# Output and feed-forward phase: the low-part split of the weight blocks is divided differently between GpSimd and the Vector engine, and the Vector engine's stream for the second token half is reordered

A Trainium2 kernel in raw Bass, reviewed for correctness before it was run.

## The reference

~~~python
import jax, jax.numpy as jnp
from jax import lax
import numpy as np
D_MODEL = 1024
BATCH = 1
SEQ = 1024
DEPTH = 1
N_META = 16
EPS = 1e-6
MLA_HEADS = 8
Q_LORA_RANK = 384
KV_LORA_RANK = 256
QK_NOPE_DIM = 128
QK_ROPE_DIM = 64
V_HEAD_DIM = 128
MLA_WIDTH = MLA_HEADS * V_HEAD_DIM
ROPE_THETA = 10000.0
Q_BLOCK = 128
HGRN_KEY_DIM = 128
HGRN_HEADS = D_MODEL // HGRN_KEY_DIM
HGRN_VAL_DIM = D_MODEL // HGRN_HEADS
HGRN_K_WIDTH = HGRN_HEADS * HGRN_KEY_DIM
HGRN_V_WIDTH = HGRN_HEADS * HGRN_VAL_DIM
CHUNK = 64
SUB_CHUNK = 16
N_SUB = CHUNK // SUB_CHUNK
HGRN_PAD = CHUNK - N_META
D_FF = -(-8 * D_MODEL // (3 * 256)) * 256
IN_SIZES = [Q_LORA_RANK, KV_LORA_RANK, QK_ROPE_DIM,
            HGRN_K_WIDTH, HGRN_K_WIDTH, HGRN_K_WIDTH, HGRN_V_WIDTH, HGRN_V_WIDTH,
            D_MODEL, D_MODEL]
IN_WIDTH = int(sum(IN_SIZES))
IN_SPLIT = [int(v) for v in np.cumsum(IN_SIZES)[:-1]]
kernel_name = "hybrid_mla_hgrn2_gated_encoder"
def rms_norm(x, gain):
    xf = x.astype(jnp.float32)
    y = xf * lax.rsqrt(jnp.mean(xf * xf, axis=-1, keepdims=True) + EPS)
    return (y * gain.astype(jnp.float32)).astype(x.dtype)
def rope_tables(length):
    inv = ROPE_THETA ** (-jnp.arange(0, QK_ROPE_DIM, 2, dtype=jnp.float32) / QK_ROPE_DIM)
    ang = jnp.arange(length, dtype=jnp.float32)[:, None] * inv[None, :]
    return jnp.cos(ang), jnp.sin(ang)
def apply_rope(x, cos, sin):
    xf = x.astype(jnp.float32)
    x1, x2 = jnp.split(xf, 2, axis=-1)
    return jnp.concatenate([x1 * cos - x2 * sin, x2 * cos + x1 * sin], axis=-1).astype(x.dtype)
def mla(c_q, c_kv, k_rope_raw, g_cq, g_ckv, w_uq, w_ukv, cos, sin):
    B, L, _ = c_q.shape
    q = (rms_norm(c_q, g_cq) @ w_uq).reshape(B, L, MLA_HEADS, QK_NOPE_DIM + QK_ROPE_DIM)
    q_nope, q_rope = q[..., :QK_NOPE_DIM], q[..., QK_NOPE_DIM:]
    q_rope = apply_rope(q_rope, cos[:, None, :], sin[:, None, :])
    kv = (rms_norm(c_kv, g_ckv) @ w_ukv).reshape(B, L, MLA_HEADS, QK_NOPE_DIM + V_HEAD_DIM)
    k_nope, v = kv[..., :QK_NOPE_DIM], kv[..., QK_NOPE_DIM:]
    k_rope = apply_rope(k_rope_raw, cos, sin)
    scale = (QK_NOPE_DIM + QK_ROPE_DIM) ** -0.5
    def attend(qn, qr):
        s = (jnp.einsum('bqhd,bkhd->bhqk', qn, k_nope)
             + jnp.einsum('bqhr,bkr->bhqk', qr, k_rope)).astype(jnp.float32) * scale
        p = jax.nn.softmax(s, axis=-1).astype(v.dtype)
        return jnp.einsum('bhqk,bkhd->bqhd', p, v)
    o_meta = attend(q_nope[:, :N_META], q_rope[:, :N_META])
    n_blk = (L - N_META) // Q_BLOCK
    def blocks(t):
        return jnp.moveaxis(t[:, N_META:].reshape(B, n_blk, Q_BLOCK, *t.shape[2:]), 1, 0)
    o_real = lax.map(lambda a: attend(a[0], a[1]), (blocks(q_nope), blocks(q_rope)))
    o_real = jnp.moveaxis(o_real, 0, 1).reshape(B, L - N_META, MLA_HEADS, V_HEAD_DIM)
    return jnp.concatenate([o_meta, o_real], axis=1).reshape(B, L, MLA_WIDTH)
def gla_chunkwise(q, k, v, g):
    B, H, T, dk = q.shape
    dv = v.shape[-1]
    n = T // CHUNK
    def chunks(t):
        return jnp.moveaxis(t.reshape(B, H, n, CHUNK, t.shape[-1]), 2, 0)
    valid = (jnp.arange(CHUNK)[None, :] < (jnp.arange(N_SUB)[:, None] + 1) * SUB_CHUNK)[:, :, None]
    causal = jnp.tril(jnp.ones((CHUNK, CHUNK), dtype=bool))
    def step(S, inp):
        q_c, k_c, v_c, g_c = inp
        b = jnp.cumsum(g_c, axis=2)
        bs = b.reshape(B, H, N_SUB, SUB_CHUNK, dk)
        gs = g_c.reshape(B, H, N_SUB, SUB_CHUNK, dk)
        b_ref = bs[:, :, :, 0] - gs[:, :, :, 0]
        q_r = q_c.reshape(B, H, N_SUB, SUB_CHUNK, dk) * jnp.exp(bs - b_ref[:, :, :, None])
        expo = b_ref[:, :, :, None, :] - b[:, :, None, :, :]
        k_r = jnp.where(valid, k_c[:, :, None] * jnp.exp(jnp.where(valid, expo, 0.0)), 0.0)
        a = jnp.einsum('bhitd,bhisd->bhits', q_r, k_r).reshape(B, H, CHUNK, CHUNK)
        a = jnp.where(causal, a, 0.0)
        o = jnp.einsum('bhts,bhsv->bhtv', a, v_c) + jnp.einsum('bhtd,bhdv->bhtv', q_c * jnp.exp(b), S)
        b_last = b[:, :, -1:]
        S = jnp.exp(b_last)[:, :, 0, :, None] * S + jnp.einsum(
            'bhcd,bhcv->bhdv', k_c * jnp.exp(b_last - b), v_c)
        return S, o
    S0 = jnp.zeros((B, H, dk, dv), jnp.float32)
    _, o = lax.scan(step, S0, (chunks(q), chunks(k), chunks(v), chunks(g)))
    return jnp.moveaxis(o, 0, 2).reshape(B, H, T, dv)
def hgrn2(q_raw, f_fwd, f_bwd, i_raw, g_raw, lb, g_norm):
    B, L, _ = q_raw.shape
    pad = ((0, 0), (0, 0), (HGRN_PAD, 0), (0, 0))
    def heads(t, d):
        return jnp.pad(t.reshape(B, L, HGRN_HEADS, d).transpose(0, 2, 1, 3), pad)
    q = heads(jax.nn.silu(q_raw), HGRN_KEY_DIM)
    v = heads(i_raw, HGRN_VAL_DIM)
    def direction(f_logit, lb_d, flip):
        f = lb_d + (1.0 - lb_d) * jax.nn.sigmoid(f_logit.astype(jnp.float32))
        k = heads((1.0 - f).astype(q.dtype), HGRN_KEY_DIM)
        g = heads(jnp.log(f), HGRN_KEY_DIM)
        if flip:
            rev = lambda t: jnp.flip(t, axis=2)
            return rev(gla_chunkwise(rev(q), rev(k), rev(v), rev(g)))
        return gla_chunkwise(q, k, v, g)
    o = direction(f_fwd, lb[0], False) + direction(f_bwd, lb[1], True)
    o = rms_norm(o[:, :, HGRN_PAD:], g_norm)
    o = o.transpose(0, 2, 1, 3).reshape(B, L, HGRN_V_WIDTH).astype(q_raw.dtype)
    return o * jax.nn.silu(g_raw)
def setup_inputs(seed: int = 0) -> dict:
    key = jax.random.key(seed)
    ks = jax.random.split(key, 20)
    f32 = jnp.float32
    nrm = lambda k, shape, fan_in: jax.random.normal(k, shape, f32) * fan_in ** -0.5
    gain = lambda k, shape: 1.0 + 0.02 * jax.random.normal(k, shape, f32)
    return {
        "x": jax.random.normal(ks[0], (BATCH, SEQ, D_MODEL), f32),
        "meta_tokens": jax.random.normal(ks[1], (N_META, D_MODEL), f32),
        "g_mix_pre": gain(ks[2], (DEPTH, D_MODEL)),
        "w_in": nrm(ks[3], (DEPTH, D_MODEL, IN_WIDTH), D_MODEL),
        "g_cq": gain(ks[4], (DEPTH, Q_LORA_RANK)),
        "g_ckv": gain(ks[5], (DEPTH, KV_LORA_RANK)),
        "w_uq": nrm(ks[6], (DEPTH, Q_LORA_RANK, MLA_HEADS * (QK_NOPE_DIM + QK_ROPE_DIM)), Q_LORA_RANK),
        "w_ukv": nrm(ks[7], (DEPTH, KV_LORA_RANK, MLA_HEADS * (QK_NOPE_DIM + V_HEAD_DIM)), KV_LORA_RANK),
        "lb_logits": 0.1 * jax.random.normal(ks[8], (DEPTH + 1, 2, HGRN_K_WIDTH), f32),
        "g_hgrn": gain(ks[9], (DEPTH, HGRN_VAL_DIM)),
        "w_o": nrm(ks[10], (DEPTH, D_MODEL, D_MODEL), D_MODEL),
        "g_mix_post": gain(ks[11], (DEPTH, D_MODEL)),
        "g_ffn_pre": gain(ks[12], (DEPTH, D_MODEL)),
        "w_gate": nrm(ks[13], (DEPTH, D_MODEL, D_FF), D_MODEL),
        "w_up": nrm(ks[14], (DEPTH, D_MODEL, D_FF), D_MODEL),
        "w_down": nrm(ks[15], (DEPTH, D_FF, D_MODEL), D_FF),
        "g_ffn_post": gain(ks[16], (DEPTH, D_MODEL)),
    }
def reference(x, meta_tokens, g_mix_pre, w_in, g_cq, g_ckv, w_uq, w_ukv, lb_logits, g_hgrn,
              w_o, g_mix_post, g_ffn_pre, w_gate, w_up, w_down, g_ffn_post):
    B = x.shape[0]
    meta = jnp.broadcast_to(meta_tokens.astype(x.dtype)[None], (B, N_META, D_MODEL))
    h = jnp.concatenate([meta, x], axis=1)
    L = h.shape[1]
    cos, sin = rope_tables(L)
    lb_all = jnp.cumsum(jax.nn.softmax(lb_logits.astype(jnp.float32), axis=0), axis=0)
    for l in range(DEPTH):
        hn = rms_norm(h, g_mix_pre[l])
        proj = hn @ w_in[l]
        c_q, c_kv, k_rope, hq, hf_fwd, hf_bwd, hi, hg, gate_a, gate_h = jnp.split(proj, IN_SPLIT, axis=-1)
        a = mla(c_q, c_kv, k_rope, g_cq[l], g_ckv[l], w_uq[l], w_ukv[l], cos, sin)
        r = hgrn2(hq, hf_fwd, hf_bwd, hi, hg, lb_all[l], g_hgrn[l])
        mixed = jax.nn.sigmoid(gate_a) * a + jax.nn.sigmoid(gate_h) * r
        h = h + rms_norm(mixed @ w_o[l], g_mix_post[l])
        hn = rms_norm(h, g_ffn_pre[l])
        ff = (jax.nn.silu(hn @ w_gate[l]) * (hn @ w_up[l])) @ w_down[l]
        h = h + rms_norm(ff, g_ffn_post[l])
    return h[:, N_META:]
_drawn_inputs = setup_inputs
def setup_inputs(seed=0):
    import zlib
    import numpy as np
    out = dict(_drawn_inputs(seed))
    spreads = {}
    factors = {'meta_tokens': 2.798,
     'g_cq': 8.0,
     'g_ckv': 8.0,
     'lb_logits': 22.475,
     'g_hgrn': 25.128,
     'g_mix_post': 3.428,
     'g_ffn_pre': 3.474,
     'g_ffn_post': 17.473}
    for name, (base, spread) in spreads.items():
        noise = np.random.default_rng([zlib.crc32(name.encode()), seed]).standard_normal(out[name].shape)
        drawn = base * np.exp(spread * noise) if base else spread * noise
        out[name] = __import__('jax').numpy.asarray(drawn.astype(out[name].dtype))
    for name, factor in factors.items():
        out[name] = (out[name] * factor).astype(out[name].dtype)
    return out
~~~

## The kernel before

This version passed the check below.

Parts that the change does not touch are left out, as marked.

~~~python
from contextlib import ExitStack
import numpy as np
import concourse.bass as bass
from concourse import mybir
F32 = mybir.dt.float32
F32R = mybir.dt.float32r
U32 = mybir.dt.uint32
ACT = mybir.ActivationFunctionType
ALU = mybir.AluOpType
AX = mybir.AxisListType
P = 128
D = 1024
SEQ = 1024
META = 16
L = SEQ + META
ROW = 64
LP = -(-L // ROW) * ROW
RAW = -(-6 * L // ROW) * ROW
EPS = 1e-6
KT = D // P
HEADS = 8
Q_RANK, KV_RANK, ROPE = 384, 256, 64
QT, KVT = Q_RANK // P, KV_RANK // P
SM_SCALE = (P + ROPE) ** -0.5
D_FF = 2816
FT = D_FF // P
CH = 128
NCH = SEQ // CH
SUB = 32
QUARTER = D // 4
HALF = 512
GC = HALF // CH
TT = SEQ // P
CHUNKS2 = [(0, HALF), (HALF, HALF)]
CHUNKS3 = [(0, 384), (384, 384), (768, 272)]
IN_HGRN = ["ff", "fb", "q", "hg", "gh", "ga"]
# ... lines 37 to 57 left out
class Weights:
    def __init__(self, nc, t, sb):
        self.raw = sb("w_raw", [P, 2 * KT * P], F32)
        with ExitStack() as place:
            self.over_hi, self.over_lo = (place.enter_context(nc.sbuf_tensor(f"over_w_{n}", [P, 2 * KT * P], F32))
# ... lines 63 to 76 left out
def normalize_and_values(nc, t, hn_hi, hn_lo, weights):
    with ExitStack() as c:
        def sb(name, shape, dt=F32):
            return c.enter_context(nc.sbuf_tensor(name, shape, dt))
        X = sb("X", [P, KT, L])
# ... lines 82 to 90 left out
        UNITS = TT + 1
        SUMS = UNITS + 3
        token_rs = sb("token_rs", [P, 2 * UNITS])
        BANKS = 7
        bank = [c.enter_context(nc.psum_tensor(f"n_bank{i}", [P, HALF], F32)) for i in range(BANKS)]
        sum_bank = c.enter_context(nc.psum_tensor("n_sums", [P, HALF], F32))
# ... lines 97 to 109 left out
        PIECE = [slice(i * KT // 2, (i + 1) * KT // 2) for i in range(2)]
# ... lines 111 to 120 left out
        with nc.Block() as block:
# ... lines 122 to 305 left out
            def _(pe):
# ... lines 307 to 335 left out
                for n in range(BANKS, len(units)):
# ... lines 337 to 346 left out
                    if n >= UNITS + BANKS:
                        pe.wait_ge(v_copied, n + 1 - BANKS)
                    elif n >= UNITS + BANKS - 2:
                        pe.wait_ge(v_copied, n - BANKS + 1)
                    elif n >= UNITS:
                        pe.wait_ge(v_copied, n - UNITS + 1)
                    for k in range(KT):
# ... lines 354 to 357 left out
FWD, BWD = 0, 1
LATENTS = [("ckv", 0), ("cq", 0), ("cq", 1), ("cq", 2), ("ckv", 1), ("kr", 0)]
# ... lines 360 to 367 left out
OF_HEAD = Projections([CHUNKS3 if n == "ff" else CHUNKS2 for n in IN_HGRN], [0, 1, 2, 3] + [0, 1, 2] * 3)
OF_LATENTS = Projections([CHUNKS2 if n == "cq" else CHUNKS3 for n, _ in LATENTS], [0, 1, 2] * 5)
N_PROJ = OF_HEAD.after[-1]
def projections(p):
    return OF_LATENTS if p.j is None and p.base == HEADS else OF_HEAD
PE_STEPS = [(36, "turn", 0), (38, "turn", 1), (39, "updates", 0), (40, "turn", 2), (42, "updates", 1),
# ... lines 374 to 376 left out
ACT_STEPS = [("weight", 1), ("sigmoids", 0), ("chunk", 0), ("chunk", 1), ("weight", 2), ("ends_exp", 0),
# ... lines 378 to 382 left out
DVE_STEPS = [("weight", 1), ("queries", 0), ("keys", 0), ("gates", 0), ("sums", 0), ("ends_subtract", 0),
# ... lines 384 to 393 left out
def hgrn_heads(nc, t, hn_hi, hn_lo, weights):
    with ExitStack() as c:
        def sb(name, shape, dt=F32):
            return c.enter_context(nc.sbuf_tensor(name, shape, dt))
# ... lines 398 to 401 left out
        FACTORS = 6 * HALF
# ... lines 403 to 415 left out
        bank = [c.enter_context(nc.psum_tensor(f"h_bank{i}", [P, HALF], F32)) for i in range(8)]
# ... lines 417 to 443 left out
        TURNS = [(FWD, 0), (FWD, 1), (BWD, 1), (BWD, 0)]
        GROUPS = [(FWD, 0), (BWD, 0), (FWD, 1), (BWD, 1)]
        STATE_AFTER = [1, 5, 8, 12, 15]
# ... lines 447 to 452 left out
        with nc.Block() as block:
# ... lines 454 to 495 left out
            def _(act):
# ... lines 497 to 548 left out
                def copy_chunk(p, h, e):
# ... lines 550 to 553 left out
                    if h is not None and i == 0:
                        if n in ("ff", "fb"):
                            key_done.wait(act, h, 1 + (n == "fb"))
                            g_done.wait(act, h, 1 + (n == "fb"))
                        elif n == "q":
                            q_done.wait(act, h, 1)
                        elif n in ("hg", "gh"):
                            gate_done.wait(act, h, 2)
                        else:
# ... lines 563 to 569 left out
                def both(p, h):
                    for name, i in ACT_STEPS:
                        if name == "chunk":
                            copy_chunk(p, h, i)
                        elif name == "weight":
                            if more(p, i):
                                weight_hi(p, i)
                        elif h is not None:
                            steps[name](h, i)
                    for e in range(N_PROJ, projections(p).after[-1]):
# ... lines 580 to 582 left out
            def _(dve):
# ... lines 584 to 718 left out
                def both(p, h):
                    for name, i in DVE_STEPS:
                        if name == "weight":
                            if more(p, i):
                                weight_lo(p, i)
                        elif h is not None:
                            steps[name](h, i)
                iterations(dve, both)
# ... lines 727 to 833 left out
LK = (TT + 1) * P
TAIL = HALF // 2
HEAD = L - TAIL
KEYS = [(0, 384), (384, HEAD - 384), (HEAD, TAIL)]
# ... lines 838 to 840 left out
class Latents:
    def __init__(self, t, weights, memory, semaphores):
        def sb(name, shape, dt=F32):
            return memory.enter_context(t.nc.sbuf_tensor(name, shape, dt))
        def signal(name, per):
            return Signal(semaphores.enter_context(t.nc.semaphore(name)), per)
        self.mixed_first = sb("mixed_first", [P, KT, HALF])
        with ExitStack() as place:
            self.mixed_parts = {x: place.enter_context(t.nc.sbuf_tensor(f"mixed_first_{x}", [P, KT, HALF], F32R))
# ... lines 850 to 854 left out
        self.values_out = [semaphores.enter_context(t.nc.semaphore(f"mv_out{i}")) for i in range(2)]
        self.weights = (*(x[0] for x in weights.blocks()),
                        signal("aw_in", 16), signal("aw_hi_done", 1), signal("aw_lo_done", 1))
def latents(nc, t, lat):
    with ExitStack() as c:
        def sb(name, shape, dt=F32):
            return c.enter_context(nc.sbuf_tensor(name, shape, dt))
# ... lines 862 to 866 left out
        TILES = [("ckv", 0), ("ckv", 1), ("cq", 0), ("cq", 1), ("cq", 2)]
# ... lines 868 to 874 left out
        bank = [c.enter_context(nc.psum_tensor(f"l_bank{i}", [P, HALF], F32)) for i in range(8)]
# ... lines 876 to 887 left out
        BY_DVE = [("ckv", 1), ("cq", 2)]
# ... lines 889 to 1003 left out
def attention_heads(nc, t, weights, lat, used):
    with ExitStack() as c:
        def sb(name, shape, dt=F32):
            return c.enter_context(nc.sbuf_tensor(name, shape, dt))
# ... lines 1008 to 1019 left out
        TILES, QS = TT + 1, HALF // P
        LAST = L - P
        META_AT = P - META
# ... lines 1023 to 1025 left out
        RING = 3
# ... lines 1027 to 1033 left out
        s_bank = [c.enter_context(nc.psum_tensor(f"a_scores{i}", [P, 2 * HALF], F32)) for i in range(2)]
        bank = [c.enter_context(nc.psum_tensor(f"a_bank{i}", [P, HALF], F32)) for i in range(4)]
        tail_bank, turn_bank, o_bank = bank[0], bank[1:3], bank[3]
        first, second = s_bank[0][:, 0:HALF], s_bank[0][:, HALF:2 * HALF]
        PIECES = [("k", 2 * QT, KVT, ckv, a, w, out) for (a, w), out in zip(KEYS, (first, second, tail_bank[:]))]
# ... lines 1039 to 1041 left out
        NP_ = len(PIECES)
        OF_SEGMENT = (range(5), range(5, 7))
        BY_ACT = [i for i, piece in enumerate(PIECES) if not piece[0].startswith("rope")]
# ... lines 1045 to 1071 left out
        with nc.Block() as block:
# ... lines 1073 to 1213 left out
            def _(dve):
# ... lines 1215 to 1277 left out
                def segment(cur, nxt, p, which):
                    last = p is None
                    after = 2 if which == 0 else OF_SEGMENT[1][0]
                    if p is not None:
                        for i in OF_SEGMENT[which]:
                            piece(p, i)
                            if i == after and cur is not None:
                                normalize(cur, QS - 1)
                    elif cur is not None:
                        normalize(cur, QS - 1)
                    if cur is not None:
# ... lines 1289 to 1319 left out
            def _(pe):
                def project(p, i):
                    _, first_w, n, of, a, w, out = PIECES[i]
                    if i == 0:
                        w_lo_done.wait(pe, p, 1)
                        exp_done.wait(pe, p, QS - 1, lag=1)
                    elif i == 2:
                        exp_done.wait(pe, p, QS, lag=1)
                    elif i == 3:
                        piece_read.wait(pe, p, 1)
                    elif i == 4:
                        piece_read.wait(pe, p, 2)
                    elif i == 5:
                        exp_done.wait(pe, p, 2 * QS - 1, lag=1)
                        piece_read.wait(pe, p, 5)
# ... lines 1335 to 1428 left out
def output_and_ffn(nc, t, weights, mixed_first, mixed_out):
    with ExitStack() as c:
        def sb(name, shape, dt=F32):
            return c.enter_context(nc.sbuf_tensor(name, shape, dt))
        def shared(*tensors):
            with ExitStack() as place:
                return [place.enter_context(nc.sbuf_tensor(n, shape, dt)) for n, shape, dt in tensors]
        MP_ = KT // 2
        DIRECT = 4
        PAIRS = (FT - DIRECT) // 2
        MATS = 2 * PAIRS
        LAST_PAIR = FT - 2
        AHEAD = 5
        PRODUCTS = 7
# ... lines 1443 to 1461 left out
        bank = [c.enter_context(nc.psum_tensor(f"f_bank{i}", [P, HALF], F32)) for i in range(8)]
# ... lines 1463 to 1470 left out
        K1, K2 = slice(0, MP_), slice(MP_, KT)
        T1, T2, T3, T4 = range(4)
        t_raw = {T1: n[0][:, K1, :], T2: n[1][:, K2, :], T3: n[1][:, K1, :], T4: n[0][:, K2, :]}
        operand = [{x: in_first[x][:, K1, :] for x in in_first}, {x: t_parts[x][:, T2] for x in t_parts},
                   {x: in_first[x][:, K2, :] for x in in_first}, {x: t_parts[x][:, T1] for x in t_parts},
                   {x: t_parts[x][:, T3] for x in t_parts}, {x: in_second[x][:, K2, :] for x in in_second},
                   {x: t_parts[x][:, T4] for x in t_parts}]
# ... lines 1478 to 1480 left out
        def hidden(x, s, f):
            if s == 0:
                p = f + 4 if f < LAST_PAIR - 1 else f - LAST_PAIR + 1
            elif f < AHEAD:
                p = 24 + f if f < 4 else 3
            else:
                return hidden(x, 0, f - AHEAD)
            place, first = [(in_first, 0), (t_parts, T2), (in_first, MP_), (t_parts, T1), (t_parts, T3),
                            (in_second, MP_), (t_parts, T4)][p // 4]
            if place is t_parts:
# ... lines 1491 to 1509 left out
        OUT_BLOCKS = 2 * KT
        TILES = 2 * DIRECT
        DOWN = OUT_BLOCKS + 2 * TILES
        BLOCKS = DOWN + 6 * KT
# ... lines 1514 to 1535 left out
        BY_POOL = [0, 1, 2, 4, 6]
        last_added = {x: sem(f"result_added_by_{x}") for x in ("dve", "pool")}
        LAST_OF_BLOCK = (KT - 1, 2 * KT - 1, FT - 1)
        GROUPS = [range(4 * g, min(4 * g + 4, FT)) for g in range(6)]
# ... lines 1540 to 1557 left out
        with nc.Block() as block:
            @block.sync
            def _(sp):
                def load(b):
# ... lines 1562 to 1564 left out
                    if b < OUT_BLOCKS:
                        src = t.d["w_out"][b % KT]
                    elif b < DOWN:
                        src = t.d["w_ffn"][(b - OUT_BLOCKS) % TILES]
                    else:
                        src = t.d["w_ffn"][2 * FT + (b - DOWN) % (3 * KT)]
                    sp.dma_start(w_raw[b % 2][:], src).then_inc(w_in[b % 2], 16)
                def store_h(s, first, n=MP_):
# ... lines 1573 to 1590 left out
                def load_hidden(s, g):
                    if s == 0:
                        if g in (1, 2):
                            sp.wait_ge(w_used, 2 * TILES)
                        elif g == 4:
                            sp.wait_ge(hid_lo, 4)
                        else:
                            sp.wait_ge(set_lo_done, PRODUCTS * (MATS - (g == 0)))
                    elif g == 2:
                        sp.wait_ge(pair_prod, 4 * PAIRS)
                    else:
# ... lines 1602 to 1625 left out
                for b in range(5, OUT_BLOCKS):
# ... lines 1627 to 1629 left out
                    if 6 <= b < 10:
                        load_x(0, 2 * (b - 6), 2)
                    elif b in (12, 13):
                        store_h(0, MP_ * (b - 12))
                for first in (0, MP_):
                    load_x(1, first, MP_)
                for b in range(OUT_BLOCKS, DOWN):
                    load(b)
                    e = b - OUT_BLOCKS - 4
# ... lines 1639 to 1645 left out
                store_prod(TILES - 2)
                sp.wait_ge(w_hi_done, DOWN - 1)
                sp.wait_ge(w_lo_done, DOWN - 1)
                load_pair(1)
                store_prod(TILES - 1)
                for mat in range(MATS):
                    pair = mat // 2
                    if mat % 2 == 0 and pair:
                        store_pair(pair - 1, 3)
                    if mat + 2 < MATS:
                        load_pair(mat + 2)
                    if mat == MATS - 2:
                        for g in (1, 2, 0):
                            load_hidden(0, g)
                    if mat % 2 and mat != MATS - 1:
                        for i in range(3):
                            store_pair(pair, i)
                load_hidden(0, 3)
                load(DOWN)
                load(DOWN + 1)
                for i in range(2):
                    sp.wait_ge(hid_out[i], 16 * 2 * (PAIRS - 1))
                load_hidden(0, 4)
                load(DOWN + 2)
                store_pair(PAIRS - 1, 1)
                load(DOWN + 3)
                store_pair(PAIRS - 1, 2)
                for i in range(2):
                    sp.wait_ge(hid_out[i], 16 * (2 * PAIRS - 1))
                for b in range(DOWN + 4, BLOCKS):
                    load(b)
                    if b - DOWN in (6, 8, 10, 12, 17, 24):
                        load_hidden(1, (6, 8, 10, 12, 17, 24).index(b - DOWN))
                    if b == DOWN + 3 * KT + 4:
                        load_h2(0)
                        load_h2(1)
                    if b == DOWN + 3 * KT + 16:
                        store(0, 0, KT)
                for m in range(0, KT, 2):
                    store(1, m, 2)
                sp.wait_ge(stored, 16 * 5)
            @block.gpsimd
            def _(pool):
                def add_square(e):
                    m = e % KT
                    if m == 0:
                        return
                    pool.wait_ge(o_squared, e + 1)
                    if m == 1 and e > KT:
                        pool.wait_ge(o_summed, 1)
                    if m > 1:
                        pool.wait_ge(o_added, e // KT * (KT - 1) + m - 1)
                    pool.tensor_tensor(y_sum[:], square[(e - 1) % 2] if m == 1 else y_sum[:], square[e % 2],
                                       ALU.add).then_inc(o_added, 1)
                def weight_lo(b):
                    pool.wait_ge(w_hi_done, b)
                    pool.tensor_tensor(w_lo[b % 2][:], w_raw[b % 2][:], w_hi[b % 2][:].bitcast(F32),
                                       ALU.subtract).then_inc(w_lo_done, 1)
                def product_lo(mat, i):
                    pool.wait_ge(set_hi_done, PRODUCTS * mat + i + 1)
                    pool.tensor_tensor(set_lo[:, i], product_source(mat, i), set_hi[:, i].bitcast(F32), ALU.subtract
                                       ).then_inc(set_lo_done, 1)
                for e in range(OUT_BLOCKS - 1):
                    add_square(e)
                pool.wait_ge(w_lo_done, OUT_BLOCKS - 1)
                weight_lo(OUT_BLOCKS)
                add_square(OUT_BLOCKS - 1)
                for b in range(OUT_BLOCKS + 1, DOWN):
                    weight_lo(b)
                for mat in range(MATS):
                    for i in range(PRODUCTS):
                        product_lo(mat, i)
                pool.wait_ge(w_lo_done, DOWN + 1)
                for b in range(DOWN + 2, BLOCKS):
                    weight_lo(b)
                for m in BY_POOL:
                    add_last(pool, "pool", m)
            @block.scalar
            def _(act):
                def weight_hi(b):
                    act.wait_ge(w_in[b % 2], 16 * ((b + 1) // 2))
                    if 2 <= b < OUT_BLOCKS + 2:
                        act.wait_ge(o_done, b - 1)
                    elif b >= OUT_BLOCKS + 2:
                        act.wait_ge(w_used, b - 1 - OUT_BLOCKS)
                    if b == DOWN:
                        act.wait_ge(hid_lo, 8)
                    act.copy(w_hi[b % 2][:], w_raw[b % 2][:]).then_inc(w_hi_done, 1)
                def inverse_rms_of(dst, src, summed_, used, done, s):
                    act.wait_ge(summed_, s + 1)
                    if s:
                        act.wait_ge(used, KT)
                    act.activation(dst[:], src[:], ACT.Ln, bias=t.gain("eps", 0), scale=1.0 / D).then_inc(done, 1)
                    act.wait_ge(done, 2 * s + 1)
                    act.activation(dst[:], dst[:], ACT.Exp, scale=-0.5).then_inc(done, 1)
                def o_inverse_rms(s):
                    inverse_rms_of(rs, out_sum_bank, o_summed, o_scaled, o_rs, s)
                def h_inverse_rms(s):
                    inverse_rms_of(rs2, h_sum_bank, h_summed, n_done, h_rs, s)
                def mixed_hi(k):
                    act.wait_ge(m_in[k // MP_], 16)
                    act.copy(in_second["hi"][:, k, :], mixed_raw[:, k, :]).then_inc(m_hi, 1)
                def projected(b):
                    s, m = b // KT, b % KT
                    act.wait_ge(o_done, b + 1)
                    act.copy(h[s][:, m, :], bank[b % 2][:]).then_inc(o_copied, 1)
                    if b >= 2:
                        before = b - 2
                        act.wait_ge(o_added, before // KT * (KT - 1) + max(before % KT, 1))
                    act.activation(square[b % 2], bank[b % 2][:], ACT.Square).then_inc(o_squared, 1)
                def square_h(m):
                    act.wait_ge(h_done, m + 1)
                    act.activation(h_square[m], h[0][:, m, :], ACT.Square).then_inc(h_squared, 1)
                def square_h_second(m):
                    act.wait_ge(h_done, KT + m + 1)
                    act.wait_ge(h_added, KT + m - 1 if m else KT)
                    act.activation(ring[m % 2], h[1][:, m, :], ACT.Square).then_inc(h_squared, 1)
                def normed_hi(s, m):
                    act.wait_ge(n_done, KT * s + m + 1)
                    act.copy(ffn_in[s]["hi"][:, m, :], n[s][:, m, :]).then_inc(n_hi, 1)
                def sigmoid(e):
                    act.wait_ge(w_used, 2 * e + 1)
                    act.wait_ge(prod_done, e)
                    act.activation(silu[:], gate_bank[:], ACT.Sigmoid).then_inc(sig_done, 1)
                def t_hi(count, i):
                    act.wait_ge(t_made, count)
                    if count == 1:
                        act.wait_ge(h_out, 48)
                    act.copy(t_parts["hi"][:, i], t_raw[i]).then_inc(t_hi_done, 1)
                def product_hi(mat, i):
# ... lines 1776 to 1778 left out
                    if mat:
                        act.wait_ge(product, PRODUCTS * (mat - 1) + i + 1)
                    elif i == 0:
                        act.wait_ge(t_lo_done, 4)
                    act.copy(set_hi[:, i], product_source(mat, i)).then_inc(set_hi_done, 1)
# ... lines 1784 to 1788 left out
                def pair_sigmoid(mat, i):
                    pair = mat // 2
                    act.wait_ge(taken, 6 * mat + (2, 4, 5, 6)[i])
                    if pair == PAIRS - 1 and i == 2:
                        act.wait_ge(hid_lo, LAST_PAIR + 1)
                    elif pair or i >= 2:
                        act.wait_ge(hid_out[i % 2], 16 * (2 * pair + i // 2))
                    act.activation(hid[i % 2], gate_block[i % 2], ACT.Sigmoid).then_inc(pair_sig, 1)
                def hidden_hi(s, f):
# ... lines 1798 to 1802 left out
                    if s == 0:
                        act.wait_ge(product, PRODUCTS * (MATS - 1) + (f // 4 + 2 if f < LAST_PAIR else 1))
                    elif before < 0:
                        act.wait_ge(product, PRODUCTS * MATS)
                    elif before in LAST_OF_BLOCK:
                        act.wait_ge(w_used, 2 * TILES + 3 * (KT - 1) + before // KT + 1)
                    else:
# ... lines 1810 to 1885 left out
                sigmoid(4)
                t_hi(1, T1)
                weight_hi(OUT_BLOCKS + 11)
                t_hi(2, T3)
# ... lines 1890 to 1916 left out
                for f in GROUPS[2]:
                    hidden_hi(0, f)
                weight_hi(DOWN)
                weight_hi(DOWN + 1)
                for f in GROUPS[3]:
                    hidden_hi(0, f)
# ... lines 1923 to 1926 left out
                pair_sigmoid(MATS - 1, 3)
                weight_hi(DOWN + 2)
                hidden_hi(0, LAST_PAIR + 1)
                pair_sigmoid(MATS - 1, 2)
                act.preload_act_table_set("natural_log_exp_and_others")
                for e in range(2 * KT):
# ... lines 1933 to 1937 left out
                    for part in range(3):
# ... lines 1939 to 1941 left out
                        if e == KT + 1 and part == 1:
                            inverse_rms(0)
                        b = DOWN + 3 * e + part + 2
                        if DOWN + 2 < b < BLOCKS:
                            weight_hi(b)
                result(1, KT - 1)
                inverse_rms(1)
            @block.vector
            def _(dve):
# ... lines 1951 to 1972 left out
                def clear_h_sum(s):
# ... lines 1974 to 1976 left out
                    dve.wait_ge(h_zeroed, s + 1)
                def weight_lo_out(b):
                    dve.wait_ge(w_hi_done, b)
                    dve.tensor_tensor(w_lo[b % 2][:], w_raw[b % 2][:], w_hi[b % 2][:].bitcast(F32),
                                      ALU.subtract).then_inc(w_lo_done, 1)
                def silu_of(e):
                    dve.wait_ge(sig_done, e + 1)
                    dve.tensor_tensor(silu[:], silu[:], gate_bank[:], ALU.mult).then_inc(silu_done, 1)
                def prod_of(e):
                    dve.wait_ge(w_used, 2 * e + 2)
                    dve.wait_ge(silu_done, e + 1)
# ... lines 1988 to 1990 left out
                def make_t(count, out, a, b):
                    if count > 1:
                        dve.wait_ge(t_made, count - 1)
                    dve.tensor_tensor(out, a, b, ALU.subtract).then_inc(t_made, 1)
                def t_lo(count, i):
                    dve.wait_ge(t_hi_done, count)
                    dve.tensor_tensor(t_parts["lo"][:, i], t_raw[i], t_parts["hi"][:, i].bitcast(F32), ALU.subtract
# ... lines 1998 to 2021 left out
                def weight_lo_down(b):
                    dve.wait_ge(w_hi_done, b)
                    if b == DOWN:
                        dve.wait_ge(hid_lo, 12)
                    dve.tensor_tensor(w_lo[b % 2][:], w_raw[b % 2][:], w_hi[b % 2][:].bitcast(F32),
# ... lines 2027 to 2034 left out
                        dve.wait_ge(summed, 1)
                    dve.memset(sq_sum[:], 0.0).then_inc(zeroed, 1)
                    dve.wait_ge(zeroed, s + 1)
                def scale(s, m):
                    dve.scalar_tensor_tensor(out=y[s][:, m, :], in0=y[s][:, m, :], scalar=t.gain("ffn_post", m),
                                             in1=rs_bank[:], op0=ALU.mult, op1=ALU.mult).then_inc(f_scaled, 1)
                def finish(m):
                    scale(0, m)
                    dve.wait_ge(f_scaled, m + 1)
                    dve.tensor_tensor(y[0][:, m, :], y[0][:, m, :], h2[0][m], ALU.add).then_inc(out_added, 1)
                weight_lo_out(1)
                clear_h_sum(0)
                for b in range(2, KT + 2):
                    weight_lo_out(b)
                    if b in (3, 4):
                        for k in range(MP_):
                            mixed_lo((b - 3) * MP_ + k)
                dve.wait_ge(o_rs, 2)
                for m in range(KT):
                    dve.wait_ge(x_in, 16 * (m // 2 + 1))
                    residual(0, m)
                    if m in (2, 5, 7):
                        weight_lo_out(KT + 2 + (2, 5, 7).index(m))
                for m in range(KT):
                    add_square(m, h_square[m])
                    if m == 4:
                        weight_lo_out(KT + 5)
                weight_lo_out(KT + 6)
                dve.wait_ge(h_rs, 2)
                for m in range(KT + 1):
                    if m < KT:
                        normalize(0, m)
                    if m:
                        normed_lo(0, m - 1)
                    if m == 3:
                        weight_lo_out(KT + 7)
                clear_h_sum(1)
                def second_residual(m):
                    residual(1, m)
                    if m:
                        add_square(KT + m - 1, ring[(m - 1) % 2])
                silu_of(0)
                dve.wait_ge(o_rs, 4)
                dve.wait_ge(x_in, 96)
                for m in range(2):
                    second_residual(m)
                prod_of(0)
                for m in range(2, 4):
                    second_residual(m)
                silu_of(1)
                for m in range(4, 6):
                    second_residual(m)
                prod_of(1)
                for m in range(6, 8):
                    second_residual(m)
                add_square(2 * KT - 1, ring[1])
                silu_of(2)
                prod_of(2)
                dve.wait_ge(h_rs, 4)
                for m in range(KT + 1):
                    if m < KT:
                        normalize(1, m)
                    if m:
                        normed_lo(1, m - 1)
                    if m == 4:
                        silu_of(3)
                prod_of(3)
                silu_of(4)
                make_t(1, t_raw[T1], n[1][:, K1, :], n[0][:, K1, :])
                make_t(2, t_raw[T3], n[1][:, K2, :], n[1][:, K1, :])
                prod_of(4)
                make_t(3, t_raw[T2], n[1][:, K2, :], t_raw[T1])
                make_t(4, t_raw[T4], n[0][:, K2, :], t_raw[T2])
                t_lo(1, T1)
                silu_of(5)
                t_lo(2, T3)
                t_lo(3, T2)
                prod_of(5)
                t_lo(4, T4)
                silu_of(6)
                prod_of(6)
                combine(0)
                silu_of(7)
                prod_of(7)
                def take(mat, i, out, made, made_at):
                    dve.wait_ge(product, PRODUCTS * mat + i + 1)
                    if made_at:
                        dve.wait_ge(taken, 6 * mat + made_at)
                    return dve.tensor_tensor(out, made[:], bank_of(mat, i)[:], ALU.add)
                for mat in range(MATS - 1):
                    gate = mat % 2
                    into = [gate_block[i % 2] for i in range(4)] if gate else [up_block[i] for i in (0, 3, 1, 2)]
                    if mat and not gate:
                        pair_silu_of(mat - 1, 3)
                    combine(mat + 1)
                    dve.wait_ge(p1_copied, mat + 1)
                    take(mat, 1, u2[:], p1, 0).then_inc(taken, 1)
                    take(mat, 2, into[0], p1, 0).then_inc(taken, 1)
                    take(mat, 3, v_sum[:], u2, 1).then_inc(taken, 1)
                    if gate:
                        pair_silu_of(mat, 0)
                    if mat == 0:
                        dve.wait_ge(prod_out, 16 * TILES)
                    take(mat, 4, u3[:], u2, 1)
                    take(mat, 4, into[1], v_sum, 3).then_inc(taken, 1)
                    if gate:
                        pair_silu_of(mat, 1)
                    take(mat, 5, into[2], v_sum, 3).then_inc(taken, 1)
                    if gate:
                        pair_silu_of(mat, 2)
                    take(mat, 6, into[3], u3, 4).then_inc(taken, 1)
                def group_lo(g):
                    for f in GROUPS[g]:
                        hidden_lo(0, f)
                end = MATS - 1
                dve.wait_ge(p1_copied, MATS)
                take(end, 1, u2[:], p1, 0).then_inc(taken, 1)
                group_lo(0)
                take(end, 2, gate_block[0], p1, 0).then_inc(taken, 1)
                group_lo(1)
                take(end, 3, v_sum[:], u2, 1).then_inc(taken, 1)
                pair_silu_of(end, 0)
                group_lo(2)
                weight_lo_down(DOWN)
                take(end, 4, u3[:], u2, 1)
                take(end, 4, gate_block[1], v_sum, 3).then_inc(taken, 1)
                weight_lo_down(DOWN + 1)
                pair_silu_of(end, 1)
                group_lo(3)
                take(end, 5, gate_block[0], v_sum, 3).then_inc(taken, 1)
                take(end, 6, gate_block[1], u3, 4).then_inc(taken, 1)
                group_lo(4)
                hidden_lo(0, LAST_PAIR)
                pair_silu_of(end, 3)
                hidden_lo(0, LAST_PAIR + 1)
                pair_silu_of(end, 2)
                clear_sum(0)
                for m in range(KT - 1):
                    add_result(m)
                    if m in (3, 4):
                        for f in range(3 * (m - 3), min(3 * (m - 2), AHEAD)):
                            hidden_lo(1, f)
                for f in range(AHEAD, FT):
                    hidden_lo(1, f)
                add_result(KT - 1)
# ... lines 2180 to 2196 left out
            def _(pe):
# ... lines 2198 to 2234 left out
                def multiply(mat, i):
                    pe.wait_ge(set_lo_done, PRODUCTS * mat + i + 1)
                    if mat == 0:
                        if i == 0:
                            pe.wait_ge(h_rs, 4)
                        elif i == 4:
                            pe.wait_ge(silu_done, TILES)
                        elif i == 5:
                            pe.wait_ge(prod_done, TILES)
                    elif i == 1:
                        pe.wait_ge(p1_copied, mat)
                    elif i:
                        pe.wait_ge(taken, 6 * (mat - 1) + i - 1)
                    elif mat >= 2:
                        pe.wait_ge(taken, 6 * (mat - 1))
                    x = operand[i]
# ... lines 2251 to 2254 left out
                def down(s, m):
                    e = s * KT + m
                    if e >= 2:
                        pe.wait_ge(y_squared, e - 1)
                    elif m == 0:
                        pe.wait_ge(taken, 6 * (MATS - 1))
                    else:
                        pe.wait_ge(p1_copied, MATS)
                    for part in range(3):
                        b = DOWN + 3 * e + part
                        pe.wait_ge(w_lo_done, b)
                        fs = range(part * KT, min((part + 1) * KT, FT))
# ... lines 2267 to 2302 left out
class Shared:
    def __init__(self, nc, ctx):
        self.nc, self.sems, self.taken = nc, ctx, []
    def sem(self, name):
        handle = self.sems.enter_context(self.nc.semaphore(name))
# ... lines 2308 to 2315 left out
GAIN_WIDTHS = [("mix_pre", KT), ("cq", QT), ("ckv", KVT), ("hgrn", 1), ("mix_post", KT), ("ffn_pre", KT),
# ... lines 2317 to 2321 left out
N_GAINS = _at
CONSTS = [("ones", P), ("ident", P), ("fold", P), ("mask_f", P), ("mask_b", P)]
N_CONSTS = P * len(CONSTS)
# ... lines 2325 to 2334 left out
def bass_hybrid_encoder_layer(nc, d, out):
    with ExitStack() as ctx:
# ... lines 2337 to 2339 left out
        t.d_v = nc.dram_tensor("values", (P, TT + 1, D), F32, kind="Internal").ap()
        t.d_mv = nc.dram_tensor("attention_values", (P, TT + 1, D), F32, kind="Internal").ap()
        t.d_mixed = nc.dram_tensor("mixed", (HEADS, P, HALF), F32, kind="Internal").ap()
        t.d_h2 = nc.dram_tensor("h2", (P, KT, SEQ), F32, kind="Internal").ap()
        t.d_hidden = nc.dram_tensor("hidden", (2, P, FT, HALF), F32, kind="Internal").ap()
        t.out = out
        t.d_ga = nc.dram_tensor("gate_out", (HEADS, P, SEQ), F32, kind="Internal").ap()
        t.d_r = nc.dram_tensor("hgrn_out", (HEADS, P, SEQ), F32, kind="Internal").ap()
        t.consts = ctx.enter_context(nc.sbuf_tensor("consts", [P, N_CONSTS], F32))
        t.gains = ctx.enter_context(nc.sbuf_tensor("gains", [P, N_GAINS], F32))
        t.lb = ctx.enter_context(nc.sbuf_tensor("lb", [P, 2 * HEADS], F32))
        t.omlb = ctx.enter_context(nc.sbuf_tensor("one_minus_lb", [P, 2 * HEADS], F32))
        t.momlb = ctx.enter_context(nc.sbuf_tensor("minus_one_minus_lb", [P, 2 * HEADS], F32))
        ctx.enter_context(nc.sbuf_tensor("to_row", [P, 40], F32))
        weights = Weights(nc, t, lambda name, shape, dt: ctx.enter_context(nc.sbuf_tensor(name, shape, dt)))
        with nc.sbuf_tensor("raw", [P, RAW], F32) as raw:
            t.raw = raw
            with nc.sbuf_tensor("hn_hi", [P, KT, LP], F32R) as hi, nc.sbuf_tensor("hn_lo", [P, KT, LP], F32R) as lo, \
                    nc.sbuf_tensor("values_h", [P, TT + 1, P], F32) as t.values_h:
# ... lines 2359 to 2410 left out
def kernel(**inputs):
# ... lines 2412 to 2415 left out
    d = {k[3:]: nc.dram_tensor(k, v.shape, mybir.dt.from_np(v.dtype), kind="ExternalInput").ap()
         for k, v in arrays.items()}
    out = nc.dram_tensor("out", (P, KT, SEQ), F32, kind="ExternalOutput").ap()
# ... lines 2419 to 2422 left out
~~~

## The change

The low halves of the eight gate/up weight blocks for the second token half move from GpSimd to the Vector engine. GpSimd can then reach the product splits of the paired matrices sooner. On the Vector engine the eight subtractions are spread between normalization, silu, product and difference steps, each placed near the point where its high half is ready. The neighbouring silu, product and `make_t`/`t_lo` steps are reordered so that the TensorEngine keeps getting blocks.

~~~diff
--- before.py
+++ after.py
@@ -1709,9 +1709,9 @@
                     add_square(e)
                 pool.wait_ge(w_lo_done, OUT_BLOCKS - 1)
                 weight_lo(OUT_BLOCKS)
                 add_square(OUT_BLOCKS - 1)
-                for b in range(OUT_BLOCKS + 1, DOWN):
+                for b in range(OUT_BLOCKS + 1, OUT_BLOCKS + TILES):
                     weight_lo(b)
                 for mat in range(MATS):
                     for i in range(PRODUCTS):
                         product_lo(mat, i)
@@ -2093,29 +2093,39 @@
                 dve.wait_ge(h_rs, 4)
                 for m in range(KT + 1):
                     if m < KT:
                         normalize(1, m)
+                    if m == 1:
+                        weight_lo_out(OUT_BLOCKS + TILES)
                     if m:
                         normed_lo(1, m - 1)
-                    if m == 4:
+                    if m == 3:
                         silu_of(3)
+                    elif m == 6:
+                        weight_lo_out(OUT_BLOCKS + TILES + 1)
                 prod_of(3)
+                weight_lo_out(OUT_BLOCKS + TILES + 2)
                 silu_of(4)
                 make_t(1, t_raw[T1], n[1][:, K1, :], n[0][:, K1, :])
+                weight_lo_out(OUT_BLOCKS + TILES + 3)
+                prod_of(4)
                 make_t(2, t_raw[T3], n[1][:, K2, :], n[1][:, K1, :])
-                prod_of(4)
+                t_lo(1, T1)
+                weight_lo_out(OUT_BLOCKS + TILES + 4)
+                silu_of(5)
                 make_t(3, t_raw[T2], n[1][:, K2, :], t_raw[T1])
+                weight_lo_out(OUT_BLOCKS + TILES + 5)
+                prod_of(5)
                 make_t(4, t_raw[T4], n[0][:, K2, :], t_raw[T2])
-                t_lo(1, T1)
-                silu_of(5)
                 t_lo(2, T3)
+                weight_lo_out(OUT_BLOCKS + TILES + 6)
+                silu_of(6)
                 t_lo(3, T2)
-                prod_of(5)
+                weight_lo_out(OUT_BLOCKS + TILES + 7)
+                prod_of(6)
                 t_lo(4, T4)
-                silu_of(6)
-                prod_of(6)
+                silu_of(7)
                 combine(0)
-                silu_of(7)
                 prod_of(7)
                 def take(mat, i, out, made, made_at):
                     dve.wait_ge(product, PRODUCTS * mat + i + 1)
                     if made_at:
~~~

## The check

The check is the build for the chip, then a run in the instruction-level simulator with its race detector on. The run must end, and the outputs must be finite and agree with the reference within bounds. The ways it can end:

A. it passes
B. a data race: two accesses to the same memory (SBUF, PSUM or DRAM) that nothing orders, a PSUM bank conflict among them
C. a semaphore race: a wait that different increments can meet, or an increment or clear that is not ordered with a wait and can change what the wait sees
D. deadlock or hang: instructions wait on each other for ever, whether the build finds the cycle, the simulator stops, or the run times out
E. NaN or inf turns up in an output or on the way
F. wrong values: finite, but they differ from the reference by more than the check allows
G. a read of memory that was never written or still holds another tile's data, or an access out of bounds
H. the build refuses the kernel: no space, an operand or instruction that the hardware rules do not allow, or a check of the builder such as low-precision accumulation
I. the chip stops the program with an error

## The review, before the run

Constants: `OUT_BLOCKS` = 16, `TILES` = 8, `DOWN` = 32, `MATS` = 18. Block 0 is prepared by an earlier phase, so `w_hi_done` and `w_lo_done` read b once block b is split.

**Count of `w_lo_done`.** Vector does 1..15, GpSimd 16..23, Vector 24..31, Vector 32 and 33, GpSimd from 34. Each block is incremented exactly once, so the totals are right. `w_lo_done`, fed by two engines and waited for block by block, also needs each handover ordered.
- Vector 15 to GpSimd 16: `pool.wait_ge(w_lo_done, OUT_BLOCKS - 1)`. Safe.
- Vector 33 to GpSimd 34: `pool.wait_ge(w_lo_done, DOWN + 1)`. Safe.
- Vector 31 to 32: same engine. Safe.
- GpSimd 23 to Vector 24: new, and no wait on `w_lo_done` stands there.

**The new handover.** `weight_lo_out(24)` waits only for `w_hi_done` ≥ 24. On ScalarE, `weight_hi(24)` waits for `w_used` ≥ 24 − 1 − 16 = 7, which means block 22 has been consumed. That proves the low half of block 22 exists, but says nothing of 23.

The earlier Vector waits give no more. `prod_of(2)` needs `w_used` ≥ 6, which is block 21. `h_rs` ≥ 4 goes back to the TensorEngine's sum of squares for the second half. It would order block 23 only if that sum is issued after block 23.

That code is left out, but the Vector schedule argues against it. `silu_of(3)` (block 22) sits inside the `normalize(1, m)` loop and `prod_of(3)` (block 23) after it. This is how normalization would be overlapped with blocks 22 and 23.

If the sum comes earlier, GpSimd's increment for 23 and the Vector engine's for 24 are unordered. With the count at 22, Vector may raise it to 23 while GpSimd is still subtracting block 23. A TensorEngine wait for `w_lo_done` ≥ 23 could then pass on the wrong increment and read an unfinished `w_lo[1]`. The load of block 25, if gated on the same count, could overwrite `w_raw[1]` under GpSimd's read.

GpSimd needs roughly 2.2 µs for 1024 elements at the 2.6 cycles per element given in the Trainium skill's GPSIMD Engine Reference. Usual timing may therefore hide this and leave the values right. A detector that looks for ordering would still report it.

**Deadlock.** ScalarE's order is unchanged and mostly hidden, so the moves need agreement with it.
- `make_t(1)` precedes `weight_lo_out(27)`, matching the visible `t_hi(1, T1)`, `weight_hi(OUT_BLOCKS + 11)`.
- `make_t(2)` follows 27 and precedes 28, matching the visible `t_hi(2, T3)`.
- `weight_lo_out(28)` and `silu_of(5)` now precede `make_t(3)`. This stops if ScalarE has `t_hi(3, T2)` before `weight_hi(28)`.
- `silu_of(3)` moved from m = 4 to 3. This stops if `normed_hi(1, 4)` precedes `sigmoid(3)`.
- `t_lo(4)` now follows `prod_of(6)`, and `combine(0)` follows `silu_of(7)`. Either stops if a `product_hi(0, ·)` that needs it comes before the sigmoid concerned.

The new order looks matched to ScalarE, but these cannot be closed from the shown lines.

**Buffers found safe.**
- `w_lo[b % 2]` reuse: the `w_hi_done` wait carries `w_used` for block b − 2.
- `gate_bank` and `silu`: `sigmoid(e)` waits `prod_done` ≥ e, and `prod_of(e-1)` precedes `silu_of(e)` for every e.
- `make_t` keeps its 1, 2, 3, 4 order and its `t_made` waits. On the Vector engine T1 is only read by `t_lo(1)` and `make_t(3)`.
- `t_lo(i)` still waits `t_hi_done` ≥ i, with counts rising in the same order.
- SP's `w_lo_done` ≥ 31 before `load_pair(1)` still needs every block.
- `product_lo` on GpSimd is still held by `set_hi_done`.

**Numerics and build.** It is the same fp32 subtraction on another engine, with no new tensor, shape or dtype.

Least trust: the GpSimd-to-Vector handover between blocks 23 and 24.

Chances: A 27%, B 7%, C 46%, D 16%, E 0.5%, F 1.5%, G 1%, H 0.5%, I 0.5%.

Forecast: C

## The result

The version failed with a semaphore race.

~~~text
SemaphoreRace: DVE (I-10914) increments semaphore 239:fw_lo_done from 23 to 24 and is not ordered after SP (I-8699)'s wait for it >= 23, which can be met by Pool (I-9101) (incremented it to 23) and also by this update: on hardware the wait may pass after either.
~~~

## The repair

A later version passed the same check. Against the failing version:

~~~diff
--- before.py
+++ after.py
@@ -2089,18 +2089,19 @@
                     second_residual(m)
                 add_square(2 * KT - 1, ring[1])
                 silu_of(2)
                 prod_of(2)
                 dve.wait_ge(h_rs, 4)
                 for m in range(KT + 1):
                     if m < KT:
                         normalize(1, m)
                     if m == 1:
+                        dve.wait_ge(w_lo_done, OUT_BLOCKS + TILES - 1)
                         weight_lo_out(OUT_BLOCKS + TILES)
                     if m:
                         normed_lo(1, m - 1)
                     if m == 3:
                         silu_of(3)
                     elif m == 6:
                         weight_lo_out(OUT_BLOCKS + TILES + 1)
                 prod_of(3)
                 weight_lo_out(OUT_BLOCKS + TILES + 2)
@@ -2117,20 +2118,20 @@
                 prod_of(5)
                 make_t(4, t_raw[T4], n[0][:, K2, :], t_raw[T2])
                 t_lo(2, T3)
                 weight_lo_out(OUT_BLOCKS + TILES + 6)
                 silu_of(6)
                 t_lo(3, T2)
                 weight_lo_out(OUT_BLOCKS + TILES + 7)
                 prod_of(6)
                 t_lo(4, T4)
+                combine(0)
                 silu_of(7)
-                combine(0)
                 prod_of(7)
                 def take(mat, i, out, made, made_at):
                     dve.wait_ge(product, PRODUCTS * mat + i + 1)
                     if made_at:
                         dve.wait_ge(taken, 6 * mat + made_at)
                     return dve.tensor_tensor(out, made[:], bank_of(mat, i)[:], ALU.add)
                 for mat in range(MATS - 1):
                     gate = mat % 2
                     into = [gate_block[i % 2] for i in range(4)] if gate else [up_block[i] for i in (0, 3, 1, 2)]
~~~

## Which parts matter

Each of these was run through the same check:

- only the part of the repair at lines 2098 to 2098 (from `weight_lo_out(OUT_BLOCKS + TILES)`) of the failing version: deadlocked ("DeadlockException: Deadlock detected! / simulate(): machine quiescent with 59 timeline(s) still parked — deadlock: /   core 0 I-10992: parked on SemWait { wait: SyncWait { sync_type: semaphore, id: 199, ant_name: Some("ffn_sig_done"), wait_mode: sem_ge_imm, wait_value: Some(8), wait_reg: None }, receive_overhead_ns: 7 }")
- only the part of the repair at lines 2126 to 2127 (from `silu_of(7)`) of the failing version: failed with a semaphore race, as before

## Why

**The fault.** The counter `w_lo_done` passes from GpSimd to the Vector engine between blocks 23 and 24, and nothing orders the two increments.

In the changed code GpSimd splits blocks 16 to 23: one call `weight_lo(OUT_BLOCKS)`, then `for b in range(OUT_BLOCKS + 1, OUT_BLOCKS + TILES)`. It starts from 15, so its eight increments end at 23. The Vector engine's next increment is `weight_lo_out(OUT_BLOCKS + TILES)`, block 24. These are the report's "from 23 to 24" on DVE and "incremented it to 23" on Pool.

`weight_lo_out(24)` waits only for `w_hi_done` ≥ 24. ScalarE's `weight_hi(24)` waits for `w_used` ≥ 24 − 1 − 16 = 7, which says that block 22 was consumed and nothing of block 23. `h_rs` ≥ 4 did not order it either, since the report stands.

So the Vector engine may raise the counter from 22 to 23 while GpSimd is still splitting block 23. SP's wait for 23 can then pass on the wrong increment. In the simulated run GpSimd came first, and the detector reported the order that was possible. Before the change GpSimd split both 23 and 24, in program order.

Which SP line holds the wait is not visible. By the arithmetic it fits the load of block 25, which reuses `w_raw[1]` after block 23.

**A second fault behind it.** The run with only the added wait deadlocked on `ffn_sig_done` ≥ 8. The value fits `silu_of(7)`, whose wait is `dve.wait_ge(sig_done, e + 1)`.

On the Vector engine the failing order is `t_lo(4, T4)`, `silu_of(7)`, `combine(0)`, `prod_of(7)`. The likely waiter is `silu_of(7)`, and `combine(0)` stands behind it. The version before the change had `combine(0)` first.

ScalarE must issue `sigmoid(7)`. Most likely a `product_hi(0, ·)` that needs `combine(0)` stands before it in ScalarE's stream. Then ScalarE waits for `combine(0)`, and the Vector engine waits for ScalarE before reaching it. ScalarE's order at that place is not printed, so this link is inferred.

**The repair.**
- `dve.wait_ge(w_lo_done, OUT_BLOCKS + TILES - 1)` waits for 23 before block 24. Only GpSimd's increment for block 23 can then produce 23, so the Vector engine can no longer stand in for it. This is a cure: the counter again means that block 23 is split.
- Moving `combine(0)` before `silu_of(7)` removes the deadlock. It has nothing to do with the race: that part alone failed with the race as before.

Both are needed to pass. The added wait is unlikely to be the cause of the deadlock: the one parked wait that the message prints (of 59 timelines) is on another semaphore, and the version with both edits passes.

**Not settled.** Which ScalarE or TensorEngine instruction closes the deadlock cycle is not shown. Nor is it shown whether the failing version, run without the race detector, would deadlock (not run); the run with the wait alone makes it likely.

## On a chip

Yes, if GpSimd falls behind: SP could pass its wait and, if that wait guards the load of block 25, overwrite `w_raw[1]` while block 23 is still being split. This rests on the code and on the Trainium skill's SBUF page, which says that a GpSimd instruction reading SBUF is fully blocked behind a Vector instruction with two SBUF inputs that started first. Block 23 has a head start of about one block, so the harm may be rare, but the deadlock that the single-part run exposed would stop the kernel whatever the timing if the inferred cycle is right.

## The review in hindsight

The forecast was right, and for the reason the tool gave. The deciding step was to list every handover of `w_lo_done` and look for a wait at each: 15 to 16 and 33 to 34 had one, and 23 to 24 had none. Turning `weight_hi(24)` into `w_used` ≥ 7 then showed that the high-half wait reaches only block 22.

The review put the TensorEngine's wait first and the load of block 25 second. The tool named SP, so the second fits the report.

It also listed the place of the deadlock: "`combine(0)` follows `silu_of(7)`. Either stops if a `product_hi(0, ·)` that needs it comes before the sigmoid concerned." It then wrote "The new order looks matched to ScalarE, but these cannot be closed from the shown lines." The run with the added wait alone, beside the pass with both edits, shows that the new place of `combine(0)` was wrong. ScalarE's lines there are left out, so the visible code could not settle it. The diff did show that the old, passing order had `combine(0)` first.

## What to carry to other kernels

When work that increments a shared counting semaphore moves from one engine to another, list every point where the incrementing engine changes and look there for a wait on that same counter, for the value at which the earlier engine stops, or for another wait that proves that step. A wait on a related semaphore may prove only an earlier step.

When one engine's in-order stream is reshuffled, check each moved producer against the other engines' unchanged order. A checker reports one fault first, and a deadlock can stand behind a reported race.
